# A change to a kernel

A Trainium2 kernel in raw Bass. Each change is traced through the code before it is run; then its result is given, and at the end why.

## The inputs

From the reference program:

~~~python
D_MODEL = 1024
BATCH = 1
SEQ = 1024
DEPTH = 1
DEC_BATCH = 1
DEC_SEQ = 512
PAST_LEN = 128
N_HEADS_M = 4
DH_M = 256
W_M = N_HEADS_M * DH_M
CHUNK = 64
N_HEADS_A = 16
N_KV_A = 4
GROUP_A = N_HEADS_A // N_KV_A
DH_A = 64
W_A = N_HEADS_A * DH_A
Q_BLOCK = 128
GRID_W = 64
AXIS_DIM = DH_A // 2
ROPE_THETA = 10000.0
EPS = 1e-6
SPLIT_SIZES = (W_M, W_M, W_M, W_M, W_M, 4 * N_HEADS_M,
               W_A, N_KV_A * DH_A, N_KV_A * DH_A, W_A, D_MODEL, D_MODEL)
N_IN_COLS = sum(SPLIT_SIZES)
kernel_name = "hybrid_mlstm_gqa_axial_encoder"
_drawn_inputs = setup_inputs
def setup_inputs(seed: int = 0) -> dict:
    key = jax.random.key(seed)
    ks = jax.random.split(key, 14)
    nrm = jax.random.normal
    x_prompt = nrm(ks[0], (BATCH, SEQ, D_MODEL), jnp.float32)
    x_sample = nrm(ks[1], (DEC_BATCH, DEC_SEQ, D_MODEL), jnp.float32)
    w_in = nrm(ks[2], (DEPTH, D_MODEL, N_IN_COLS), jnp.float32) * D_MODEL ** -0.5
    ib = 0.1 * nrm(ks[3], (DEPTH, 2, 1, N_HEADS_M), jnp.float32)
    fb = jnp.linspace(3.0, 6.0, N_HEADS_M, dtype=jnp.float32) + 0.1 * nrm(ks[4], (DEPTH, 2, 1, N_HEADS_M), jnp.float32)
    b_if = jnp.concatenate([ib, fb], axis=2)
    norm_pre = 1.0 + 0.05 * nrm(ks[5], (DEPTH, D_MODEL), jnp.float32)
    q_gain = 1.0 + 0.05 * nrm(ks[6], (DEPTH, DH_A), jnp.float32)
    k_gain = 1.0 + 0.05 * nrm(ks[7], (DEPTH, DH_A), jnp.float32)
    w_mo = nrm(ks[8], (DEPTH, W_M, D_MODEL), jnp.float32) * W_M ** -0.5
    w_ao = nrm(ks[9], (DEPTH, W_A, D_MODEL), jnp.float32) * W_A ** -0.5
    w_out = nrm(ks[10], (DEPTH, D_MODEL, D_MODEL), jnp.float32) * D_MODEL ** -0.5
    norm_final = 1.0 + 0.05 * nrm(ks[11], (D_MODEL,), jnp.float32)
    return {"x_prompt": x_prompt, "x_sample": x_sample, "w_in": w_in, "b_if": b_if,
            "norm_pre": norm_pre, "q_gain": q_gain, "k_gain": k_gain, "w_mo": w_mo,
            "w_ao": w_ao, "w_out": w_out, "norm_final": norm_final}
def setup_inputs(seed=0):
    import zlib
    import numpy as np
    out = dict(_drawn_inputs(seed))
    spreads = {}
    factors = {'q_gain': 8.0, 'k_gain': 8.0, 'w_ao': 2.946}
    for name, (base, spread) in spreads.items():
        noise = np.random.default_rng([zlib.crc32(name.encode()), seed]).standard_normal(out[name].shape)
        drawn = base * np.exp(spread * noise) if base else spread * noise
        out[name] = __import__('jax').numpy.asarray(drawn.astype(out[name].dtype))
    for name, factor in factors.items():
        out[name] = (out[name] * factor).astype(out[name].dtype)
    return out
~~~

## The kernel

This version passes the check below. Parts that the changes do not touch are left out, as marked.

~~~python
import concourse.bass as bass
from concourse import mybir
from contextlib import ExitStack
F32 = mybir.dt.float32
F32R = mybir.dt.float32r
ALU = mybir.AluOpType
ACT = mybir.ActivationFunctionType
AX = mybir.AxisListType
P = 128
D = 1024
SEQS = (1024, 512)
T = sum(SEQS)
TT = T // P
CH = 512
NCH = T // CH
KT = D // P
HM, DM = 4, 256
HA, KVA, DA = 16, 4, 64
GRP = HA // KVA
EPS = 1e-6
CREDIT = 1
W_M, W_A, W_KV = HM * DM, HA * DA, KVA * DA
# ... lines 23 to 28 left out
R_QM, R_OM, R_ZM, R_ZA, R_GM, R_END = 0, 2 * W_M, 3 * W_M, 4 * W_M, 4 * W_M + W_A, 4 * W_M + W_A + 2 * D
S_QA, S_KVA, S_VM, S_END = 0, W_A, W_A + 2 * W_KV, W_A + 2 * W_KV + W_M
UNIT = 512
CB = UNIT // P
NB = 6
NG = 12
QUADS = NG // 4
# ... lines 36 to 43 left out
    def sb(self, name, shape, dt=F32):
        return self.enter_context(self.nc.sbuf_tensor(f"{self.tag}_{name}", shape, dt))
    def pb(self, name, shape, dt=F32):
        return self.enter_context(self.nc.psum_tensor(f"{self.tag}_{name}", shape, dt))
    def sem(self, name):
        self.used.append(self.nc.alloc_semaphore(f"{self.tag}_{name}"))
        self.nc.gpsimd.sem_inc(self.used[-1], CREDIT)
        return self.used[-1]
    def sems(self, name, n):
        return [self.sem(f"{name}{i}") for i in range(n)]
# ... lines 54 to 60 left out
        self.act_hi = sc.sb("act_hi", [P, KT, T], F32R)
        self.act_lo = sc.sb("act_lo", [P, KT, T], F32R)
        self.w_hi = sc.sb("w_hi", [P, 2, KT, UNIT], F32R)
        self.w_lo = sc.sb("w_lo", [P, 2, KT, UNIT], F32R)
        self.raw = sc.sb("raw", [P, KT, UNIT])
        self.stage = sc.sb("stage", [P, QUADS, 4, CH])
        self.acc = [sc.pb(f"acc{b}", [P, CH]) for b in range(NB)]
        self.raw_loaded = sc.sem("raw_loaded")
        self.hi_split = sc.sems("hi_split", 2)
        self.lo_split = sc.sems("lo_split", 2)
        self.acc_full = sc.sems("acc_full", 2)
        self.evacuated = sc.sems("evacuated", NB)
        self.stored = sc.sems("stored", QUADS)
# ... lines 74 to 77 left out
        for _, late, kind, n in order:
# ... lines 79 to 87 left out
def load_unit(sp, g, w_cols, slot, pair, width=UNIT):
    sp.wait_ge(g.lo_split[1 - slot], CREDIT + KT * (pair + slot))
    sp.dma_start(g.raw[:, :, 0:width], w_cols).then_inc(g.raw_loaded, 16)
def split_hi_unit(nc, dve, g, slot, pair, width=UNIT):
# ... lines 92 to 95 left out
def split_lo_unit(nc, pool, g, slot, pair, width=UNIT):
# ... lines 97 to 100 left out
def product(nc, pe, out, stat_hi, stat_lo, mov_hi, mov_lo, before_k=None):
    for k in range(KT):
        if before_k:
            before_k(k)
        nc.tensor.matmul(out, stat_hi(k), mov_hi(k), start=(k == 0), stop=False)
        nc.tensor.matmul(out, stat_hi(k), mov_lo(k), start=False, stop=False)
        last = nc.tensor.matmul(out, stat_lo(k), mov_hi(k), start=False, stop=(k == KT - 1))
    return last
def multiply_unit(nc, pe, g, slot, pair, features, groups=NG, act_ready=None, before_group=None):
    for n in range(groups):
# ... lines 111 to 114 left out
        def before_k(k, n=n):
            if n == 0:
                pe.wait_ge(g.hi_split[slot], CREDIT + KT * pair + k + 1)
                pe.wait_ge(g.lo_split[slot], CREDIT + KT * pair + k + 1)
            if act_ready:
                act_ready(n, k)
        if features:
            c, cb = (n // CB, n % CB) if groups == NG else (n, 0)
# ... lines 123 to 130 left out
def drain_unit(nc, act, g, slot, pair, func, out_quad):
    unit = 2 * pair + slot
# ... lines 133 to 142 left out
def project(nc, x, w_in, norm_pre, p_feat, p_tok, gate_rows):
    with Scope(nc, "a") as sc:
        g = Gemm(sc)
        gain = sc.sb("gain", [P, D])
        ident = sc.sb("ident", [P, P])
        stat = sc.sb("stat", [P, 3, 4])
        flip = [sc.pb(f"flip{i}", [P, 4, P]) for i in range(2)]
        room = g.stage[:].rearrange("p a b c -> p (a b c)")
        xt = [room[:, j * D:(j + 1) * D] for j in range(3)]
        ht = [room[:, (3 + j) * D:(4 + j) * D] for j in range(3)]
        x_loaded = sc.sems("x_loaded", 3)
        gain_loaded = sc.sem("gain_loaded")
        ident_made = sc.sem("ident_made")
        squared = sc.sem("squared")
# ... lines 157 to 161 left out
        flipped_b = sc.sems("flipped_b", 3)
        act_hi_made = sc.sems("act_hi_made", 2)
        act_lo_made = sc.sems("act_lo_made", 2)
# ... lines 165 to 174 left out
        def over_pairs(eng, body):
            pair = 0
            for run in runs:
                if run[2] > 1:
                    with eng.Fori(0, run[2]) as i:
                        body(run, i + pair, i)
                else:
# ... lines 182 to 187 stand in the diff
                sp.dma_start(gain[:], norm_pre.to_broadcast([P, D])).then_inc(gain_loaded, 16)
                for j in range(3):
                    sp.dma_start(xt[j], x[j * P:(j + 1) * P, :]).then_inc(x_loaded[j], 16)
                sp.dma_start(g.raw[:], w_cols[:, :, runs[0][1]:runs[0][1] + UNIT]).then_inc(g.raw_loaded, 16)
                with sp.Fori(1, TT // 3) as i:
                    for j in range(3):
                        sp.wait_ge(flipped_b[j], CREDIT + i)
                        sp.dma_start(xt[j], x[bass.ds(i * 3 * P + j * P, P), :]).then_inc(x_loaded[j], 16)
# ... lines 196 to 204 left out
            def _(pool):
                make_identity(nc, pool, ident, ident_made)
                pool.wait_ge(g.raw_loaded, CREDIT + 16)
                for k in range(KT):
                    nc.gpsimd.tensor_copy(g.w_hi[:, 0, k, :], g.raw[:, k, :]).then_inc(g.hi_split[0], 1)
# ... lines 210 to 248 left out
            def _(act):
# ... lines 250 to 267 left out
                def body(run, pair, i):
                    features, _, _, func, at = run
                    for slot in range(2):
                        if features:
                            rows = p_feat[bass.ds(i * 2 * UNIT + at + slot * UNIT, UNIT), :]
                            rows = rows.rearrange("(b p) t -> p b t", p=P)
# ... lines 274 to 322 left out
HALF = 32
def prepare_gates(nc, gate_rows, b_if, neg_max, floor, a_cols):
    with Scope(nc, "g") as sc:
        rows = 2 * HALF
# ... lines 327 to 332 left out
        a_out, m_out, f_out = (sc.sb(n, [rows, T]) for n in ("a_out", "m_out", "f_out"))
        cols = sc.sb("cols", [P, HM, NDIR, TT])
        ident = sc.sb("ident", [P, P])
        flip = [sc.pb(f"flip{i}", [P, TT // 2, rows]) for i in range(2)]
        ident_made, zeroed, loaded, chain, acts = (sc.sem(n) for n in
                                                   ("ident_made", "zeroed", "loaded", "chain", "acts"))
        a_final, m_final, f_final, flipped, cols_made, stored = (sc.sem(n) for n in (
            "a_final", "m_final", "f_final", "flipped", "cols_made", "stored"))
        fwd, bwd = slice(0, HALF), slice(HALF, rows)
        seqs, at = [], 0
        for n in SEQS:
            seqs.append(slice(at, at + n))
# ... lines 345 to 350 stand in the diff
                sp.wait_ge(zeroed, CREDIT + 4)
                for d, r in ((0, 0), (1, HALF)):
                    sp.dma_start(i_raw[r:r + HM, :], src[d, 0]).then_inc(loaded, 16)
                    sp.dma_start(f_raw[r:r + HM, :], src[d, 1]).then_inc(loaded, 16)
                    sp.dma_start(i_bias[r:r + HM, :], b_v[d, 0].rearrange("(h o) -> h o", o=1)).then_inc(loaded, 16)
                    sp.dma_start(f_bias[r:r + HM, :], b_v[d, 1].rearrange("(h o) -> h o", o=1)).then_inc(loaded, 16)
                sp.wait_ge(m_final, CREDIT + 3)
                for d, r in ((0, HALF), (1, 0)):
                    sp.dma_start(neg_max[:, d, :], m_out[r:r + HM, :]).then_inc(stored, 16)
                sp.wait_ge(f_final, CREDIT + 3)
                for d, r in ((0, HALF), (1, 0)):
                    sp.dma_start(floor[:, d, :], f_out[r:r + HM, :]).then_inc(stored, 16)
                sp.wait_ge(cols_made, CREDIT + 4)
                sp.dma_start(a_cols.rearrange("h p d t -> p h d t"), cols[:]).then_inc(stored, 16)
                sp.wait_ge(stored, CREDIT + 16 * 5)
# ... lines 366 to 371 left out
            def _(dve):
                done = [0]
                def link(ins):
                    done[0] += 1
                    ins.then_inc(chain, 1)
# ... lines 377 to 431 left out
BLK = CH // P
# ... lines 433 to 437 left out
KQ_PIECES = [("k", 0), ("q", 0), ("k", 1), ("q", 1), ("k", 2), ("q", 2)]
# ... lines 439 to 462 left out
        for k, (engine, kind) in enumerate((("pe", "den"), ("act", "abs"), ("sp", "move"), ("dve", "invert"),
                                            ("sp", "keep"), ("sp", "spread"))):
# ... lines 465 to 482 left out
def mlstm(nc, p_feat, p_tok, neg_max, floor, a_cols, inverse, g_mem):
    with Scope(nc, "m") as sc:
# ... lines 485 to 500 left out
        w_hi = [sc.sb(f"w_hi{b}", [P, CH], F32R) for b in range(2)]
        w_lo = [sc.sb(f"w_lo{b}", [P, CH], F32R) for b in range(2)]
# ... lines 503 to 513 left out
        kq_loaded = sc.sems("kq_loaded", KQ_RING)
        v_loaded = sc.sem("v_loaded")
        nmax_loaded = sc.sems("nmax_loaded", NCH)
# ... lines 517 to 520 left out
        dec_made = sc.sems("dec_made", 2)
        weighed = sc.sems("weighed", 4)
# ... lines 523 to 525 left out
        floor_loaded = sc.sems("floor_loaded", NCH)
        max_made, inv_made, inv_stored = sc.sem("max_made"), sc.sem("inv_made"), sc.sem("inv_stored")
        norm_spread = sc.sems("norm_spread", NCH)
        scaled_part, scaled = sc.sem("scaled_part"), sc.sem("scaled")
        whi_made, wlo_made = sc.sems("whi_made", 2), sc.sems("wlo_made", 2)
        valued = sc.sems("valued", 2)
        out_read, out_made, out_stored = sc.sem("out_read"), sc.sem("out_made"), sc.sem("out_stored")
        wsum_count, n_w = {}, 0
        for n, (_, _, j, _) in enumerate(units):
            n_w += 1 if j is None else (3 if j < BLK - 1 else 2)
            wsum_count[n] = n_w
        WS = n_w
        def once_more(h):
            return not (isinstance(h, int) and h == 0)
        def piece(n, pc):
            return (slice(None), slice(None), slice(pc * CH, (pc + 1) * CH)) if n != "v" else \
                (slice(None), slice(pc * BLK, (pc + 1) * BLK), slice(None))
# ... lines 543 to 548 stand in the diff
                def step(kind, c, h):
                    t = slice(c * CH, (c + 1) * CH)
                    if kind == "load kq":
                        m, (name, pc) = c, KQ_PIECES[c]
                        if m >= KQ_RING:
# ... lines 554 to 556 left out
                        sp.dma_start(raw_kq[m % KQ_RING][:], feat(R_QM + (W_M if name == "k" else 0), h, pc))\
# ... lines 558 to 607 left out
            def _(pool):
# ... lines 609 to 615 left out
                def step(kind, n, h):
                    if kind == "v low":
                        pool.wait_ge(v_hi, CREDIT + h * NCH + n + 1)
                        cut = piece("v", n)
# ... lines 620 to 646 left out
            def _(act):
                def step(kind, n, h):
                    if kind == "kq high":
                        name, pc = KQ_PIECES[n]
# ... lines 651 to 774 left out
            def _(pe):
                def kq_before(c, s):
                    return {0: 2 if s < BLK else 3, 1: 4, 2: 6}[c]
                def step(kind, n, h):
                    if kind == "scores":
# ... lines 780 to 783 left out
                        for d in range(2):
                            nc.tensor.matmul(scr[n % 4][:], hi["k"][:, d, src], hi["q"][:, d, t], start=(d == 0), stop=False)
                            nc.tensor.matmul(scr[n % 4][:], hi["k"][:, d, src], lo["q"][:, d, t], start=False, stop=False)
                            ins = nc.tensor.matmul(scr[n % 4][:], lo["k"][:, d, src], hi["q"][:, d, t], start=False, stop=(d == 1))
                        ins.then_inc(scored, 1)
                    elif kind == "den":
                        pe.wait_ge(wsum_step, CREDIT + h * WS + wsum_count[FIRST[n + 1] - 1])
                        pe.wait_ge(abs_made, CREDIT + h * NCH + n)
                        for d in range(NDIR):
                            ins = nc.tensor.matmul(den[:, d, :], ones[:], wsum[n][:, d, :], start=True, stop=True)
                        ins.then_inc(den_full, 1)
                    elif kind == "values":
# ... lines 796 to 802 left out
                        for d in range(2):
# ... lines 804 to 806 left out
                            ins = nc.tensor.matmul(hout[:, d, :], lo["v"][:, s, f], w_hi[par][:], start=False, stop=last)
# ... lines 808 to 810 left out
QK = HA + KVA
# ... lines 812 to 815 left out
        for engine, tick, kind in (
                ("sp", -0.7, "load"), ("dve", 0.0, "tables"), ("act", 0.0, "square"), ("dve", 0.15, "sum squares"),
                ("act", 0.3, "root"), ("dve", 0.35, "cosine"), ("dve", 0.4, "invert"), ("pool", 0.3, "sine"),
                ("dve", 0.75, "add"), ("pool", 0.85, "normalise"), ("act", 1.1, "high"), ("dve", 1.3, "low"),
                ("pe", 1.5, "transpose"), ("act", 1.6, "empty"), ("dve", 1.8, "empty"), ("sp", 2.0, "store")):
            plan[engine].append((tick + b, kind, b))
    return plan
def rotate(nc, p_tok, rope, q_gain, k_gain, stacks, v_stacks):
    with Scope(nc, "r") as sc:
# ... lines 825 to 828 left out
        stat = [sc.sb(f"stat{b}", [P, 3, QK]) for b in range(2)]
# ... lines 830 to 833 left out
        gain = sc.sb("gain", [P, 2, 2, DA])
# ... lines 835 to 838 left out
        loaded = sc.sems("loaded", 2)
        squared, summed, eps_added, rooted, rstd_made = (sc.sem(n) for n in (
            "squared", "summed", "eps_added", "rooted", "rstd_made"))
# ... lines 842 to 844 left out
        flipped = sc.sems("flipped", BANKS)
        emptied = sc.sems("emptied", BANKS)
        stored = sc.sems("stored", 2)
        halves = "p h (a b c) -> p h a b c"
        plan = rotation_plan()
# ... lines 850 to 855 stand in the diff
                for n, src in enumerate((q_gain, k_gain)):
                    sp.dma_start(gain[:, n, 0, :], src.to_broadcast([P, DA])).then_inc(gain_loaded, 16)
                def step(kind, b, i):
                    t, rows = i * 2 + b, bass.ds(i * (2 * P) + b * P, P)
                    if kind == "load":
                        if not at_start(i):
                            sp.wait_ge(stacked, CREDIT + 3 * t - 3)
                        sp.dma_start(x[b][:], p_tok[rows, S_QA:S_VM].rearrange("p (h d) -> p h d", d=DA))\
                            .then_inc(loaded[b], 16)
                        sp.dma_start(trig[b][:], rope[rows].rearrange("p (s d) -> p s d", d=DA)).then_inc(loaded[b], 16)
                    elif kind == "store":
                        sp.wait_ge(emptied[BY_ACT - 1], CREDIT + t + 1)
                        sp.wait_ge(emptied[BANKS - 1], CREDIT + t + 1)
                        sp.dma_start(stacks[:, :, rows].rearrange("n p t -> p n t"), flat[b][:]).then_inc(stored[b], 16)
                        sp.dma_start(v_stacks[rows], vst[b][:].rearrange("p h s d -> p h (s d)")).then_inc(stored[b], 16)
                over_turns(sp, plan["sp"], step, TT // 2, 2)
                for b in range(2):
                    sp.wait_ge(stored[b], CREDIT + 32 * (TT // 2))
            @block.gpsimd
            def _(pool):
# ... lines 876 to 882 left out
                def step(kind, b, i):
                    t = i * 2 + b
                    if kind == "sine":
                        pool.wait_ge(tab_made, CREDIT + 4 * t + 4)
                        pool.wait_ge(squared, CREDIT + t + 1)
# ... lines 888 to 999 left out
HEADS_IT = 4
UIT = NU * HEADS_IT
NCI = HEADS_IT * NCH
FLIPS = 3
QUARTERS = 4
def keys_of(q_tile):
    at = 0
# ... lines 1007 to 1041 left out
    for slot in range(2):
# ... lines 1043 to 1048 left out
def attend(nc, p_feat, stacks, v_stacks, g_att):
    with Scope(nc, "t") as sc:
# ... lines 1051 to 1067 left out
        qk_loaded = sc.sems("qk_loaded", 2)
        vg_loaded = sc.sems("vg_loaded", 2)
        scored = sc.sem("scored")
        max_made = sc.sem("max_made")
        exp_made = sc.sems("exp_made", 2)
        inv_made = sc.sem("inv_made")
        normed = sc.sem("normed")
        flipped = sc.sems("flipped", 3)
        hi_made, lo_made = sc.sems("hi_made", FLIPS), sc.sems("lo_made", FLIPS)
        multiplied = sc.sem("multiplied")
        low_made = sc.sem("low_made")
        summed = sc.sem("summed")
        gated, stored = sc.sem("gated"), sc.sems("stored", 2)
        before, per_slot = [], [0, 0, 0]
        for m, u in enumerate(units):
            before.append(per_slot[m % 3])
            per_slot[m % 3] += len(u[4])
# ... lines 1085 to 1090 stand in the diff
                def step(kind, n, g):
                    first = isinstance(g, int) and g == 0
                    if kind == "load q and k":
                        s = n
                        if not first:
                            sp.wait_ge(scored, CREDIT + g * UIT - (1 - s) * (UIT // 2))
# ... lines 1097 to 1099 left out
                        for part in range(2):
                            sp.dma_start(k_t[s][:, part:part + 1, :].bitcast(F32),
                                         stacks[bass.ds(g + HA + part * KVA, 1)].rearrange("n p t -> p n t"))\
                                .then_inc(qk_loaded[s], 16)
                    elif kind == "load v and gate":
                        s = n
                        if not first:
                            sp.wait_ge(gated, CREDIT + g * NCI - (1 - s) * (NCI // 2))
                        v = v_stacks[:, bass.ds(g, 1), :].rearrange("(t p) o d -> p t (o d)", p=P)
                        sp.dma_start(v_t[s][:].bitcast(F32), v).then_inc(vg_loaded[s], 16)
                        rows = p_feat[bass.ds(g * (HEADS_IT * DA) + (R_ZA + 2 * s * DA), 2 * DA), :]
                        sp.dma_start(gate[s][:], rows.rearrange("(n p) t -> p n t", p=DA)).then_inc(vg_loaded[s], 16)
                    elif kind == "store":
                        hd, c = n // NCH, n % NCH
                        sp.wait_ge(gated, CREDIT + g * NCI + n + 1)
                        sp.dma_start(g_att[bass.ds(g * (HEADS_IT * DA) + hd * DA, DA), c * CH:(c + 1) * CH],
                                     att[n % 2][:]).then_inc(stored[n % 2], 16)
                over_turns(sp, plan["sp"], step, KVA, UIT)
                for b in range(2):
                    sp.wait_ge(stored[b], CREDIT + 16 * KVA * NCI // 2)
# ... lines 1120 to 1188 left out
            def _(pe):
                def step(kind, n, g):
                    if kind == "scores":
# ... lines 1192 to 1196 left out
                        for i in range(len(gs)):
                            keys = slice(first * P + i * CH, first * P + (i + 1) * CH)
                            for part in range(2):
                                ins = nc.tensor.matmul(scr[n % 2][:, i * CH:(i + 1) * CH],
                                                       q_t[s][:, hd % 2, q * P:(q + 1) * P],
                                                       k_t[s][:, part, keys], start=(part == 0), stop=(part == 1))
                        ins.then_inc(scored, 1)
                    elif kind == "transpose":
                        pe.wait_ge(normed, CREDIT + g * UIT + n + 1)
                        for i, x in enumerate(units[n][4]):
                            pe.wait_ge(lo_made[x % FLIPS], CREDIT + g * per_bank[x % FLIPS] + x // FLIPS)
                            for j in range(4):
                                ins = nc.tensor.transpose(flip[x % FLIPS][:, j, :],
                                                          prob[n % 3][:, (4 * i + j) * P:(4 * i + j + 1) * P], ident[:])
                            ins.then_inc(flipped[n % 3], 1)
                    elif kind == "values":
# ... lines 1213 to 1215 left out
                        if quarter == 0:
                            y = gs[-1]
                            pe.wait_ge(lo_made[y % FLIPS], CREDIT + g * per_bank[y % FLIPS] + y // FLIPS + 1)
                            pe.wait_ge(summed, CREDIT + g * NCI + ci)
                            if ci % (NCI // 2) == 0:
                                pe.wait_ge(vg_loaded[hd // 2], CREDIT + 32 * (g + 1))
                        for i in range(quarter * tiles // QUARTERS, (quarter + 1) * tiles // QUARTERS):
                            for part, pt in enumerate((pt_hi, pt_lo)):
                                ins = nc.tensor.matmul(out[:], v_t[hd // 2][:, first + i, :], pt[ci % 2][:, i, :],
                                                       start=(i == 0 and part == 0),
                                                       stop=(i == tiles - 1 and part == 1))
                        if quarter == QUARTERS - 1:
# ... lines 1228 to 1236 stand in the diff
        w_hi = sc.sb("w_hi", [P, 2, KT, UNIT], F32R)
# ... lines 1238 to 1331 stand in the diff
                        sp.dma_start(y[(t - 1) * P:t * P, :], yt[1 - b]).then_inc(y_stored[1 - b], 16)
                sp.wait_ge(normed, CREDIT + TT)
# ... lines 1334 to 1419 stand in the diff
                        .then_inc(mean_made, 1)
                    dve.wait_ge(root_made, CREDIT + t + 1)
                    nc.vector.reciprocal(stat[:, b, 3:4], stat[:, b, 2:3]).then_inc(rstd_made, 1)
                    dve.wait_ge(rstd_made, CREDIT + t + 1)
                    nc.vector.scalar_tensor_tensor(out=yt[b], in0=yt[b], scalar=stat[:, b, 3:4], in1=gain,
                                                   op0=ALU.mult, op1=ALU.mult).then_inc(normed, 1)
# ... lines 1426 to 1461 stand in the diff
    p_feat, p_tok = scratch("p_feat", R_END, T), scratch("p_tok", T, S_END)
    gate_rows = scratch("gate_rows", 4 * HM, T)
    neg_max, floor = scratch("neg_max", HM, NDIR, T), scratch("floor", HM, NDIR, T)
# ... lines 1465 to 1477 stand in the diff
    freqs = theta ** (-np.arange(0, DA // 2, 2, dtype=np.float32) / np.float32(DA // 2))
    out = np.zeros((T, 2, 2, 2, half), np.float32)
    for axis, at in enumerate((pos // grid_w, pos % grid_w)):
        angle = at.astype(np.float32)[:, None] * freqs.astype(np.float32)
        out[:, 0, axis, :] = np.cos(angle)[:, None]
        out[:, 1, axis, 0], out[:, 1, axis, 1] = -np.sin(angle), np.sin(angle)
    return out.reshape(T, 2 * DA)
def kernel(x_prompt, x_sample, w_in, b_if, norm_pre, q_gain, k_gain, w_mo, w_ao, w_out, norm_final):
    import numpy as np
    import concourse.bacc as bacc
    from concourse.bass_utils import run_bass_kernel_spmd
# ... lines 1489 to 1503 left out
~~~

## The check

Each version is built for the chip and then run in the instruction-level simulator with its race detector on. The run must end, and the outputs must be finite and agree with the reference within bounds. A version can fail by a data race, a semaphore race, a deadlock, NaN or inf, wrong values, a read of memory that it has not written, or a refusal by the build. The simulator fills memory that was never written with NaN and refuses most reads of bytes that still belong to an earlier tile.

## Change 1, to the kernel above

~~~diff
--- before.py
+++ after.py
@@ -182,6 +182,7 @@
                     body(run, pair, 0)
                 pair += run[2]
             return pair
+        nc.all_engine_barrier()
         with nc.Block() as block:
             @block.sync
             def _(sp):
@@ -345,6 +346,7 @@
             at += n
         src = gate_rows.rearrange("(d g h) t -> d g h t", d=2, g=2)
         b_v = b_if.rearrange("l d g h -> (l d) g h")
+        nc.all_engine_barrier()
         with nc.Block() as block:
             @block.sync
             def _(sp):
@@ -543,6 +545,7 @@
         def feat(row, h, c):
             v = p_feat[bass.ds(h * DM + row, DM), c * CH:(c + 1) * CH]
             return v.rearrange("(b p) t -> p b t", p=P)
+        nc.all_engine_barrier()
         with nc.Block() as block:
             @block.sync
             def _(sp):
@@ -850,6 +853,7 @@
         q_and_k = ((0, slice(0, HA)), (1, slice(HA, QK)))
         def at_start(i):
             return isinstance(i, int) and i == 0
+        nc.all_engine_barrier()
         with nc.Block() as block:
             @block.sync
             def _(sp):
@@ -1085,6 +1089,7 @@
         per_bank = [len(range(b, groups, FLIPS)) for b in range(FLIPS)]
         def place(m, i):
             return (slice(None), slice(4 * i, 4 * i + 4), slice((m % 4) * P, (m % 4 + 1) * P))
+        nc.all_engine_barrier()
         with nc.Block() as block:
             @block.sync
             def _(sp):
@@ -1228,9 +1233,9 @@
                             ins.then_inc(multiplied, 1)
                 pe.wait_ge(ident_made, CREDIT + 2)
                 over_turns(pe, plan["pe"], step, KVA, UIT)
-STAGES = 3
+QBUFS = 3
 ACT_PCS = KT // 2
-def finish(nc, x, p_feat, g_mem, g_att, w_mo, w_ao, w_out, norm_final, part, merged, y):
+def finish(nc, x, p_feat, g_mem, g_att, w_mo, w_ao, w_out, norm_final, part, y):
     with Scope(nc, "f") as sc:
         act_hi = sc.sb("act_hi", [P, KT, T], F32R)
         act_lo = sc.sb("act_lo", [P, KT, T], F32R)
@@ -1238,94 +1243,129 @@
         w_lo = sc.sb("w_lo", [P, 2, KT, UNIT], F32R)
         raw = sc.sb("raw", [P, KT // 2, UNIT])
         act_raw = [sc.sb(f"act_raw{b}", [P, 2, CH]) for b in range(2)]
-        add = [sc.sb(f"add{b}", [P, CH]) for b in range(2)]
-        stage = sc.sb("stage", [P, QUADS, 4, CH])
+        add = sc.sb("add", [P, 2, CH])
+        stage = sc.sb("stage", [P, QBUFS, 4, CH])
         stat = sc.sb("stat", [P, 2, 4])
         acc = [sc.pb(f"acc{b}", [P, CH]) for b in range(NB)]
-        room = stage[:].rearrange("p a b c -> p (a b c)")
-        xt = [room[:, j * D:(j + 1) * D] for j in range(2)]
-        yt = [room[:, (2 + j) * D:(3 + j) * D] for j in range(2)]
-        gain, junk = room[:, 4 * D:5 * D], room[:, 5 * D:6 * D]
+        xt = [a[:].rearrange("p a b -> p (a b)") for a in act_raw]
+        yt = [stage[:, 0, 2 * b:2 * b + 2, :].rearrange("p a b -> p (a b)") for b in range(2)]
+        gain = add[:].rearrange("p a b -> p (a b)")
         raw_loaded = sc.sem("raw_loaded")
         w_hi_made, w_lo_made = sc.sem("w_hi_made"), sc.sem("w_lo_made")
         act_loaded = sc.sems("act_loaded", 2)
         act_hi_made = sc.sem("act_hi_made")
         act_lo_made = sc.sems("act_lo_made", 2)
-        acc_full = sc.sems("acc_full", 2)
+        acc_full = sc.sem("acc_full")
         evacuated = sc.sems("evacuated", NB)
-        gate_loaded = sc.sems("gate_loaded", QUADS)
-        add_loaded, gated, stored = sc.sems("add_loaded", 2), sc.sem("gated"), sc.sems("stored", QUADS)
+        gate_loaded = sc.sems("gate_loaded", QBUFS)
+        add_loaded, gated, stored = sc.sems("add_loaded", 2), sc.sem("gated"), sc.sems("stored", QBUFS)
         x_loaded, gain_loaded = sc.sems("x_loaded", 2), sc.sem("gain_loaded")
         summed, squared, mean_made, root_made, rstd_made, normed = (sc.sem(n) for n in (
             "summed", "squared", "mean_made", "root_made", "rstd_made", "normed"))
         y_stored = sc.sems("y_stored", 2)
-        UNITS_F = 2 * STAGES
-        PIECES_F = NCH * ACT_PCS
         weights = (w_mo, w_ao, w_out)
-        sources = (g_mem, g_att, merged)
+        sources = (g_mem, g_att)
+        PER_STAGE = CB * 2 * NCH
+        QS = 2 * NCH
+        firsts = [(s, c, slot, j) for s in range(2) for c in range(NCH) for slot in range(2) for j in range(CB)]
+        seconds = [(t, h) for h in range(2) for t in range(BLK)] + [(t, h) for t in range(BLK, TT) for h in range(2)]
+        second_no = {th: len(firsts) + n for n, th in enumerate(seconds)}
+        def unit(n, ks=range(KT)):
+            return [("w", n, 0, k) for k in ks]
+        def chunk(s, c, pieces=range(ACT_PCS)):
+            return [("a", s, c, i) for i in pieces]
+        lower, upper = range(KT // 2), range(KT // 2, KT)
+        splits = (unit(0, lower) + chunk(0, 0, (0, 1)) + unit(0, upper) + chunk(0, 0, (2, 3)) + unit(1)
+                  + chunk(0, 1) + chunk(0, 2) + chunk(1, 0) + chunk(1, 1) + unit(2) + unit(3) + chunk(1, 2)
+                  + chunk(2, 0) + chunk(2, 1) + unit(4) + unit(5) + chunk(2, 2))
         def fview(ap):
             return ap.rearrange("(b p) t -> p b t", p=P)
+        def piece_no(s, c, i):
+            return (s * NCH + c) * ACT_PCS + i
+        def act_cut(c, i):
+            return (slice(None), slice(2 * i, 2 * i + 2), slice(c * CH, (c + 1) * CH))
+        def source(s, c, i):
+            if s < 2:
+                return act_raw[piece_no(s, c, i) % 2][:]
+            return stage[:, (2 * c + i // 2) % QBUFS, 2 * (i % 2):2 * (i % 2) + 2, :]
+        def when_done(eng, s, c):
+            eng.wait_ge(acc_full, CREDIT + s * PER_STAGE + (c + 1) * 2 * CB)
+        nc.all_engine_barrier()
         with nc.Block() as block:
             @block.sync
             def _(sp):
                 def load_half(n, h):
-                    s, slot = n // 2, n % 2
                     if 2 * n + h > 0:
                         sp.wait_ge(w_lo_made, CREDIT + (2 * n + h) * KT // 2)
-                    v = weights[s].rearrange("(k p) n -> p k n", p=P)
-                    sp.dma_start(raw[:], v[:, h * KT // 2:(h + 1) * KT // 2, slot * UNIT:(slot + 1) * UNIT])\
+                    v = weights[n // 2].rearrange("(k p) n -> p k n", p=P)
+                    sp.dma_start(raw[:], v[:, h * KT // 2:(h + 1) * KT // 2, n % 2 * UNIT:(n % 2 + 1) * UNIT])\
                         .then_inc(raw_loaded, 16)
-                def load_act(s, c):
-                    v = fview(sources[s])
-                    for i in range(ACT_PCS):
-                        pc = (s * NCH + c) * ACT_PCS + i
+                def load_act(s, c, pieces=range(ACT_PCS)):
+                    for i in pieces:
+                        pc = piece_no(s, c, i)
                         if pc >= 2:
                             sp.wait_ge(act_lo_made[pc % 2], CREDIT + pc // 2)
-                        sp.dma_start(act_raw[pc % 2][:], v[:, 2 * i:2 * i + 2, c * CH:(c + 1) * CH])\
+                        sp.dma_start(act_raw[pc % 2][:], fview(sources[s])[:, 2 * i:2 * i + 2, c * CH:(c + 1) * CH])\
                             .then_inc(act_loaded[pc % 2], 16)
+                def load_gate(qn):
+                    s, c, slot = qn // QS, qn % QS // 2, qn % 2
+                    row = R_GM + s * D + slot * UNIT
+                    sp.dma_start(stage[:, qn % QBUFS], fview(p_feat[row:row + UNIT, :])[:, :, c * CH:(c + 1) * CH])\
+                        .then_inc(gate_loaded[qn % QBUFS], 16)
+                def part_of(q):
+                    return fview(part[q % 2 * UNIT:(q % 2 + 1) * UNIT, :])[:, :, q // 2 * CH:(q // 2 + 1) * CH]
                 load_half(0, 0)
+                load_act(0, 0, (0, 1))
                 load_half(0, 1)
-                load_act(0, 0)
+                load_act(0, 0, (2, 3))
                 load_half(1, 0)
+                for q in range(QBUFS):
+                    load_gate(q)
+                load_half(1, 1)
                 load_act(0, 1)
                 load_act(0, 2)
-                for n in range(UNITS_F - 2):
-                    s, slot = n // 2, n % 2
-                    load_half(n + 1, 1)
-                    load_half(n + 2, 0)
-                    for c in range(NCH):
-                        if n:
-                            sp.wait_ge(stored[c], CREDIT + 16 * n)
-                        v = fview(p_feat[R_GM + s * D + slot * UNIT:R_GM + s * D + (slot + 1) * UNIT, :])
-                        sp.dma_start(stage[:, c], v[:, :, c * CH:(c + 1) * CH]).then_inc(gate_loaded[c], 16)
-                    for c in range(NCH):
-                        t = slice(c * CH, (c + 1) * CH)
-                        rows = slice(slot * UNIT, (slot + 1) * UNIT)
-                        if s == 1:
-                            if slot == 0 and c == 0:
-                                for q in range(QUADS):
-                                    sp.wait_ge(stored[q], CREDIT + 16 * 2)
-                            for j in range(4):
-                                m = (slot * NCH + c) * 4 + j
-                                if m >= 2:
-                                    sp.wait_ge(gated, CREDIT + 2 * NG + m - 1)
-                                at = slot * UNIT + j * P
-                                sp.dma_start(add[m % 2][:], part[at:at + P, t]).then_inc(add_loaded[m % 2], 16)
-                        sp.wait_ge(gated, CREDIT + n * NG + 4 * c + 4)
-                        dst = (part, merged)[s]
-                        sp.dma_start(fview(dst[rows, :])[:, :, t], stage[:, c]).then_inc(stored[c], 16)
-                        if slot == 1:
-                            if s == 1:
-                                sp.wait_ge(stored[c], CREDIT + 16 * 4)
-                            load_act(s + 1, c)
-                load_half(UNITS_F - 1, 1)
-                for q in range(QUADS):
-                    sp.wait_ge(stored[q], CREDIT + 16 * 4)
+                load_half(2, 0)
+                for q in range(QS):
+                    sp.wait_ge(gated, CREDIT + 4 * q + 4)
+                    sp.dma_start(part_of(q), stage[:, q % QBUFS]).then_inc(stored[q % QBUFS], 16)
+                    if q == 1:
+                        load_act(1, 0)
+                    if q == 3:
+                        load_act(1, 1)
+                    sp.wait_ge(stored[q % QBUFS], CREDIT + 16 * (q // QBUFS + 1))
+                    load_gate(q + QBUFS)
+                    if q == 4:
+                        load_half(2, 1)
+                        load_half(3, 0)
+                load_half(3, 1)
+                for q in range(QS):
+                    for j in range(4):
+                        m = 4 * q + j
+                        if m >= 2:
+                            sp.wait_ge(gated, CREDIT + PER_STAGE + m - 1)
+                        sp.dma_start(add[:, m % 2, :], part_of(q)[:, j, :]).then_inc(add_loaded[m % 2], 16)
+                    if q == 0:
+                        load_act(1, 2)
+                        load_half(4, 0)
+                    if q % 2 == 1:
+                        for n in (q - 1, q):
+                            if n + QBUFS < QS:
+                                for i in (2 * (n % 2), 2 * (n % 2) + 1):
+                                    pc = piece_no(2, n // 2, i)
+                                    sp.wait_ge(act_lo_made[pc % 2], CREDIT + pc // 2 + 1)
+                                load_gate(QS + n + QBUFS)
+                    if q == 4:
+                        load_half(4, 1)
+                        load_half(5, 0)
+                sp.wait_ge(gated, CREDIT + 2 * PER_STAGE)
                 sp.dma_start(gain, norm_final.to_broadcast([P, D])).then_inc(gain_loaded, 16)
+                load_half(5, 1)
                 for t in range(TT):
                     b = t % 2
-                    if t >= 2:
-                        sp.wait_ge(summed, CREDIT + t - 1)
+                    if t < 2:
+                        sp.wait_ge(act_lo_made[b], CREDIT + NCH * ACT_PCS)
+                    else:
+                        sp.wait_ge(squared, CREDIT + t - 1)
                     sp.dma_start(xt[b], x[t * P:(t + 1) * P, :]).then_inc(x_loaded[b], 16)
                     if t:
                         sp.wait_ge(normed, CREDIT + t)
@@ -1334,86 +1374,79 @@
                 sp.dma_start(y[(TT - 1) * P:, :], yt[(TT - 1) % 2]).then_inc(y_stored[(TT - 1) % 2], 16)
                 for b in range(2):
                     sp.wait_ge(y_stored[b], CREDIT + 16 * TT // 2)
-            def split_order(stage_no):
-                yield from (("w", 2 * stage_no, k) for k in range(KT))
-                if stage_no == 0:
-                    yield from (("a", 0, i) for i in range(ACT_PCS))
-                    yield from (("w", 1, k) for k in range(KT // 2))
-                    yield from (("a", c, i) for c in (1, 2) for i in range(ACT_PCS))
-                    yield from (("w", 1, k) for k in range(KT // 2, KT))
-                else:
-                    yield from (("a", c, i) for c in range(NCH) for i in range(ACT_PCS))
-                    yield from (("w", 2 * stage_no + 1, k) for k in range(KT))
             @block.gpsimd
             def _(pool):
-                for s in range(STAGES):
-                    for kind, n, k in split_order(s):
-                        if kind == "w":
-                            pool.wait_ge(w_hi_made, CREDIT + n * KT + k + 1)
-                            cut = (slice(None), n % 2, k, slice(None))
-                            nc.gpsimd.tensor_sub(w_lo[cut], raw[:, k % (KT // 2), :], w_hi[cut].bitcast(F32))\
-                                .then_inc(w_lo_made, 1)
-                        else:
-                            pc = (s * NCH + n) * ACT_PCS + k
-                            pool.wait_ge(act_hi_made, CREDIT + pc + 1)
-                            cut = (slice(None), slice(2 * k, 2 * k + 2), slice(n * CH, (n + 1) * CH))
-                            nc.gpsimd.tensor_sub(act_lo[cut], act_raw[pc % 2][:], act_hi[cut].bitcast(F32))\
-                                .then_inc(act_lo_made[pc % 2], 1)
+                for kind, s, c, k in splits:
+                    if kind == "w":
+                        pool.wait_ge(w_hi_made, CREDIT + s * KT + k + 1)
+                        cut = (slice(None), s % 2, k, slice(None))
+                        nc.gpsimd.tensor_sub(w_lo[cut], raw[:, k % (KT // 2), :], w_hi[cut].bitcast(F32))\
+                            .then_inc(w_lo_made, 1)
+                    elif (s, c) != (0, 0):
+                        pc = piece_no(s, c, k)
+                        pool.wait_ge(act_hi_made, CREDIT + pc + 1)
+                        nc.gpsimd.tensor_sub(act_lo[act_cut(c, k)], source(s, c, k),
+                                             act_hi[act_cut(c, k)].bitcast(F32)).then_inc(act_lo_made[pc % 2], 1)
             @block.scalar
             def _(act):
-                for s in range(STAGES):
-                    for kind, n, k in split_order(s):
-                        if kind == "w":
-                            act.wait_ge(raw_loaded, CREDIT + 16 * (2 * n + k // (KT // 2) + 1))
-                            if n >= 2:
-                                act.wait_ge(acc_full[n % 2], CREDIT + NG * (n // 2))
-                            nc.scalar.activation(w_hi[:, n % 2, k, :], raw[:, k % (KT // 2), :], ACT.Copy)\
-                                .then_inc(w_hi_made, 1)
+                for kind, s, c, k in splits:
+                    if kind == "w":
+                        act.wait_ge(raw_loaded, CREDIT + 16 * (2 * s + k // (KT // 2) + 1))
+                        if s >= 2 and k == 0:
+                            act.wait_ge(acc_full, CREDIT + s // 2 * PER_STAGE - (CB if s % 2 == 0 else 0))
+                        nc.scalar.activation(w_hi[:, s % 2, k, :], raw[:, k % (KT // 2), :], ACT.Copy)\
+                            .then_inc(w_hi_made, 1)
+                    else:
+                        pc = piece_no(s, c, k)
+                        if s < 2:
+                            act.wait_ge(act_loaded[pc % 2], CREDIT + 16 * (pc // 2 + 1))
                         else:
-                            pc = (s * NCH + n) * ACT_PCS + k
-                            act.wait_ge(act_loaded[pc % 2], CREDIT + 16 * (pc // 2 + 1))
-                            if s:
-                                act.wait_ge(acc_full[1], CREDIT + NG * (s - 1) + 4 * n + 4)
-                            cut = (slice(None), slice(2 * k, 2 * k + 2), slice(n * CH, (n + 1) * CH))
-                            nc.scalar.activation(act_hi[cut], act_raw[pc % 2][:], ACT.Copy).then_inc(act_hi_made, 1)
+                            act.wait_ge(gated, CREDIT + PER_STAGE + 4 * (2 * c + k // 2) + 4)
+                        if s:
+                            when_done(act, s - 1, c)
+                        nc.scalar.activation(act_hi[act_cut(c, k)], source(s, c, k), ACT.Copy).then_inc(act_hi_made, 1)
                 for t in range(TT):
                     b = t % 2
                     act.wait_ge(summed, CREDIT + t + 1)
-                    nc.scalar.activation(junk, yt[b], ACT.Square, accum_out=stat[:, b, 0:1]).then_inc(squared, 1)
+                    nc.scalar.activation(xt[b], yt[b], ACT.Square, accum_out=stat[:, b, 0:1]).then_inc(squared, 1)
                     act.wait_ge(mean_made, CREDIT + t + 1)
                     nc.scalar.activation(stat[:, b, 2:3], stat[:, b, 1:2], ACT.Sqrt).then_inc(root_made, 1)
             @block.vector
             def _(dve):
-                for n in range(UNITS_F - 2):
-                    s, slot = n // 2, n % 2
-                    for m in range(NG):
-                        c, j = m // 4, m % 4
-                        dve.wait_ge(gate_loaded[c], CREDIT + 16 * (n + 1))
-                        dve.wait_ge(acc_full[slot], CREDIT + NG * s + m + 1)
-                        ins = nc.vector.tensor_mul(stage[:, c, j, :], stage[:, c, j, :], acc[m % NB][:])\
-                            .then_inc(evacuated[m % NB], 1)
-                        if s == 0:
-                            dve.wait_ge(evacuated[m % NB], CREDIT + 2 * n + m // NB + 1)
-                            dve.sem_inc(gated, 1)
-                        else:
-                            a = slot * NG + m
-                            dve.wait_ge(add_loaded[a % 2], CREDIT + 16 * (a // 2 + 1))
-                            dve.wait_ge(evacuated[m % NB], CREDIT + 2 * n + m // NB + 1)
-                            nc.vector.tensor_add(stage[:, c, j, :], stage[:, c, j, :], add[a % 2][:]).then_inc(gated, 1)
+                for i in range(ACT_PCS):
+                    dve.wait_ge(act_hi_made, CREDIT + i + 1)
+                    nc.vector.tensor_sub(act_lo[act_cut(0, i)], source(0, 0, i), act_hi[act_cut(0, i)].bitcast(F32))\
+                        .then_inc(act_lo_made[i % 2], 1)
+                for m, (s, c, slot, j) in enumerate(firsts):
+                    qn = m // 4
+                    out = stage[:, qn % QBUFS, j, :]
+                    dve.wait_ge(gate_loaded[qn % QBUFS], CREDIT + 16 * (qn // QBUFS + 1))
+                    dve.wait_ge(acc_full, CREDIT + m + 1)
+                    nc.vector.tensor_mul(out, out, acc[m % NB][:]).then_inc(evacuated[m % NB], 1)
+                    if s == 0:
+                        dve.wait_ge(evacuated[m % NB], CREDIT + m // NB + 1)
+                        dve.sem_inc(gated, 1)
+                    else:
+                        a = m - PER_STAGE
+                        dve.wait_ge(add_loaded[a % 2], CREDIT + 16 * (a // 2 + 1))
+                        dve.wait_ge(evacuated[m % NB], CREDIT + m // NB + 1)
+                        nc.vector.tensor_add(out, out, add[:, a % 2, :]).then_inc(gated, 1)
                 dve.wait_ge(gain_loaded, CREDIT + 16)
+                pc = piece_no(2, 1, ACT_PCS - 1)
+                dve.wait_ge(act_lo_made[pc % 2], CREDIT + pc // 2 + 1)
                 for t in range(TT):
                     b = t % 2
                     dve.wait_ge(x_loaded[b], CREDIT + 16 * (t // 2 + 1))
                     if t >= 2:
                         dve.wait_ge(y_stored[b], CREDIT + 16 * (t // 2))
                     for h in range(2):
-                        m = 2 * t + h
-                        dve.wait_ge(acc_full[h], CREDIT + NG * 2 + t + 1)
+                        m = second_no[t, h]
+                        dve.wait_ge(acc_full, CREDIT + m + 1)
                         cols = slice(h * CH, (h + 1) * CH)
                         nc.vector.tensor_add(yt[b][:, cols], xt[b][:, cols], acc[m % NB][:]).then_inc(evacuated[m % NB], 1)
                     for h in range(2):
-                        m = 2 * t + h
-                        dve.wait_ge(evacuated[m % NB], CREDIT + 8 + m // NB + 1)
+                        m = second_no[t, h]
+                        dve.wait_ge(evacuated[m % NB], CREDIT + m // NB + 1)
                     dve.sem_inc(summed, 1)
                     dve.wait_ge(squared, CREDIT + t + 1)
                     nc.vector.tensor_scalar(stat[:, b, 1:2], stat[:, b, 0:1], 1.0 / D, EPS, ALU.mult, ALU.add)\
@@ -1426,36 +1459,30 @@
             @block.tensor
             def _(pe):
                 def act_ready(s, c, k):
-                    pc = (s * NCH + c) * ACT_PCS + k // 2
+                    pc = piece_no(s, c, k // 2)
                     pe.wait_ge(act_lo_made[pc % 2], CREDIT + pc // 2 + 1)
-                for n in range(UNITS_F - 2):
-                    s, slot = n // 2, n % 2
-                    for m in range(NG):
-                        c, cb = m // 4, m % 4
-                        if n or m >= NB:
-                            pe.wait_ge(evacuated[m % NB], CREDIT + 2 * n + m // NB)
-                        def before_k(k):
-                            if m == 0:
-                                pe.wait_ge(w_lo_made, CREDIT + n * KT + k + 1)
-                            if slot == 0 and cb == 0:
-                                act_ready(s, c, k)
-                        t, o = slice(c * CH, (c + 1) * CH), slice(cb * P, (cb + 1) * P)
-                        product(nc, pe, acc[m % NB][:], lambda k: w_hi[:, slot, k, o], lambda k: w_lo[:, slot, k, o],
-                                lambda k: act_hi[:, k, t], lambda k: act_lo[:, k, t], before_k)\
-                            .then_inc(acc_full[slot], 1)
-                for t in range(TT):
-                    for h in range(2):
-                        m = 2 * t + h
-                        pe.wait_ge(evacuated[m % NB], CREDIT + 8 + m // NB)
-                        def before_k(k):
-                            if t == 0:
-                                pe.wait_ge(w_lo_made, CREDIT + (4 + h) * KT + k + 1)
-                            if h == 0 and t % 4 == 0:
-                                act_ready(2, t // 4, k)
-                        o = slice(t * P, (t + 1) * P)
-                        product(nc, pe, acc[m % NB][:], lambda k: act_hi[:, k, o], lambda k: act_lo[:, k, o],
-                                lambda k: w_hi[:, h, k, :], lambda k: w_lo[:, h, k, :], before_k)\
-                            .then_inc(acc_full[h], 1)
+                for m, (s, c, slot, cb) in enumerate(firsts):
+                    if m >= NB:
+                        pe.wait_ge(evacuated[m % NB], CREDIT + m // NB)
+                    def before_k(k):
+                        if c == 0 and cb == 0:
+                            pe.wait_ge(w_lo_made, CREDIT + (2 * s + slot) * KT + k + 1)
+                        if slot == 0 and cb == 0:
+                            act_ready(s, c, k)
+                    t, o = slice(c * CH, (c + 1) * CH), slice(cb * P, (cb + 1) * P)
+                    product(nc, pe, acc[m % NB][:], lambda k: w_hi[:, slot, k, o], lambda k: w_lo[:, slot, k, o],
+                            lambda k: act_hi[:, k, t], lambda k: act_lo[:, k, t], before_k).then_inc(acc_full, 1)
+                for t, h in seconds:
+                    m = second_no[t, h]
+                    pe.wait_ge(evacuated[m % NB], CREDIT + m // NB)
+                    def before_k(k):
+                        if t == 0:
+                            pe.wait_ge(w_lo_made, CREDIT + (4 + h) * KT + k + 1)
+                        if h == 0 and t % BLK == 0:
+                            act_ready(2, t // BLK, k)
+                    o = slice(t * P, (t + 1) * P)
+                    product(nc, pe, acc[m % NB][:], lambda k: act_hi[:, k, o], lambda k: act_lo[:, k, o],
+                            lambda k: w_hi[:, h, k, :], lambda k: w_lo[:, h, k, :], before_k).then_inc(acc_full, 1)
 def encoder_layer(nc, x, w_in, b_if, norm_pre, q_gain, k_gain, w_mo, w_ao, w_out, norm_final, rope, y):
     def scratch(name, *shape):
         return nc.dram_tensor(name, shape, F32, kind="Internal").ap()
@@ -1465,13 +1492,13 @@
     a_cols = scratch("a_cols", HM, P, NDIR, TT)
     stacks, v_stacks = scratch("stacks", NST, P, T), scratch("v_stacks", T, KVA, P)
     g_mem, g_att = scratch("g_mem", W_M, T), scratch("g_att", W_A, T)
-    part, merged = scratch("part", D, T), scratch("merged", D, T)
+    part = scratch("part", D, T)
     project(nc, x, w_in, norm_pre, p_feat, p_tok, gate_rows)
     prepare_gates(nc, gate_rows, b_if, neg_max, floor, a_cols)
     mlstm(nc, p_feat, p_tok, neg_max, floor, a_cols, scratch("inverse", NDIR * CH), g_mem)
     rotate(nc, p_tok, rope, q_gain, k_gain, stacks, v_stacks)
     attend(nc, p_feat, stacks, v_stacks, g_att)
-    finish(nc, x, p_feat, g_mem, g_att, w_mo, w_ao, w_out, norm_final, part, merged, y)
+    finish(nc, x, p_feat, g_mem, g_att, w_mo, w_ao, w_out, norm_final, part, y)
 def rope_table(np):
     grid_w, half, theta = 64, DA // 4, 10000.0
     pos = np.concatenate([np.arange(n) for n in SEQS])
~~~

### Trace

1. Diff in order.
 - Six `nc.all_engine_barrier()` lines, one before each `nc.Block()` (project, prepare_gates, mlstm, rotate, attend, finish).
 - `STAGES` becomes `QBUFS = 3`; the `merged` DRAM tensor and argument go.
 - `add` becomes one `[P, 2, CH]` tensor; `stage` is `[P, QBUFS, 4, CH]`; `xt` aliases `act_raw`, `yt` aliases `stage[:, 0]`, `gain` aliases `add`; `junk` goes, Square writes `xt[b]`.
 - `acc_full` becomes one semaphore.
 - Group order becomes `firsts` (s, c, slot, j), then `seconds`; `splits` fixes the ScalarE and GpSimd order.
 - SP is rewritten; stage 2 reads merged data straight from `stage`.
 - DVE makes `act_lo` for chunk (0,0).
 - PE, ACT and pool loops follow; callers drop `merged`.

2. Numbers: KT=8, CB=4, NB=6, NCH=3, ACT_PCS=4, PER_STAGE=24, QS=6, BLK=4, TT=12. Space: `add` is 2x512 floats as before, `stage` 3x4x512 as before, the rest are views. No growth.

3. Barriers. Each stands after the semaphores are made and credited by `nc.gpsimd.sem_inc`, in straight-line code outside any Fori. They add order and remove none. Scope's entry and exit lines are left out; nothing printed conflicts.

4. Operands. `source` gives `[P, 2, 512]` either way, matching `act_cut`. DVE `tensor_sub` reads F32 SBUF views and writes F32R. GpSimd touches SBUF only. `tensor_mul` and `tensor_add` have one PSUM input each, as the Trainium skill requires for VectorE. `yt[b]` is 2x512 contiguous elements, 1024, like `xt` and `gain`.

5. Does SP's opening deadlock? Half 0 loads, pieces 0,1 load, half (0,1) waits `w_lo_made` 4, which pool reaches on unit 0 lower. Pieces 2,3 wait `act_lo_made[0]` and `[1]` at 1, made by DVE before its group loop. Half (1,0) waits 8, (1,1) waits 12, then pieces 4..11, then (2,0) at 16. `splits` runs unit 0 lower, pieces 0,1, unit 0 upper, pieces 2,3, unit 1, chunks (0,1), (0,2): the same arrival order. No cycle.

6. `act_lo_made` now has two incrementing engines. Could pool's piece 4 count before DVE's piece 2? Pool waits `act_hi_made` 5, ACT needs piece 4 loaded, and SP issues that only after `act_lo_made[0]` has 2, which are DVE's pieces 0 and 2. Piece 5 likewise follows 1 and 3. The chain orders the increments.

7. First-stage q loop.
 - q=0: `gated` 4, store, `stored[0]` 16, gate 3 into slot 0.
 - q=1: `gated` 8; `load_act(1, 0)` loads pieces 12..15. Piece 14 waits for piece 12's low half; ACT's `when_done(act, 0, 0)` is `acc_full` 8, already met.
 - q=3: `gated` 16, pieces 16..19 need `acc_full` 16, met.
 - q=4: `gated` 20; half (2,1) waits `w_lo_made` 20, and unit 2 needs `acc_full` 24-4=20. Groups 16..19 are the last of slot 0, so overwriting slot 0 is safe.
 - q=5: gate 8; half (3,1) waits 28, unit 3 needs `acc_full` 24.
 Every `part` store is awaited on `stored` before the second loop reads `part`.

8. Second loop. `add` m=0,1 load freely; m=2 waits `gated` 25, the add that used slot 0. Group 24 waits for unit 2 and pieces 12..15, and gate 6 is the third load of slot 0 (48).
 - q=0 then loads pieces 20..23; ACT reaches them after units 2 and 3, whose halves are all issued. Half (4,0) waits 32, unit 3 finished.
 - q=1: SP waits for pieces 24..27. ACT needs `gated` 28 and 32 and `acc_full` 32. PE's group 31 needs bank 1 emptied of group 25; DVE has add loads through a=7, so group 31 is reached without SP. Then gates 9 and 10 overwrite slots 0 and 1 after their readers finish.
 - q=3: pieces 28,29 need `gated` 36 and `acc_full` 40; group 39 needs group 33 emptied, available. Gate 11 overwrites slot 2, their source.
 - q=4: half (4,1) waits 36, unit 4 needs `acc_full` 44; adds through a=19 are loaded, enough to reach it. Half (5,0) waits 40.
 - q=5: a=20..23 use gate 11, `gate_loaded[2]` 64.
 No cycle.

9. Is the merged mapping right? Piece i of chunk c reads slot `(2 * c + i // 2) % 3`, rows `2 * (i % 2)` onward. For c=1, i=2: slot 0, holding qn=9, that is c=1 with weight slot 1, features 512 up, k=4,5. Agrees. Chunk 2 uses slots 1 and 2 (qn 10, 11), never slot 0, and waits `gated` 44 and 48 plus `acc_full` 48.

10. `yt` overwrites slot 0, last read by pieces 30 and 31. DVE waits `act_lo_made[1]` 16, piece 31. Is piece 30 covered, its increment being on the other semaphore? Both are pool instructions; the Trainium skill (GPSIMD page) has each core finish its share of one before starting the next, and completion needs all eight, so piece 31 complete means piece 30 read. ACT's reads precede through `act_hi_made` 32.

11. `xt` overwrites `act_raw`: SP waits `act_lo_made[b]` 12, exactly pieces 0..23. `gain` overwrites `add` after `gated` 48. From t=2, x waits `squared` t-1, so Square's write into `xt[b]` is finished, itself behind `summed` and both DVE reads.

12. `seconds` order: h=0 t=0..3 are groups 48..51, h=1 are 52..55. DVE at t=0 needs 48 and 52. PE issues through 53 with only `firsts` evacuations; 54 needs bank 0 emptied of 48, done at t=0. t=2 needs 50 and 54; t=3 needs 51 and 55 (55 needs 49). Per bank the evacuation order is 48 before 54, 49 before 55, so the counts `m // NB + 1` are exact. Groups 56 on alternate as DVE reads them. The single `acc_full` counts issue order; the Trainium skill says matmuls complete in program order, so `m + 1` names group m.

13. Output tail: t=1 stores y0 on `normed` 1; DVE t=2 waits `y_stored[0]` 16. The last store and both final waits (16*6) agree. DMA semaphores: each slot's next load follows the consumer of the previous one, so no two loads share a count in flight.

14. Weighing. The riskiest new access is `yt` over `stage[:, 0]`, closed by `dve.wait_ge(act_lo_made[pc % 2], CREDIT + pc // 2 + 1)` with pool's order; next is merged data kept in slots while gates 9..11 reload, closed by SP's wait on both pieces. No fault was found; what remains is the unprinted Scope code beside the barriers. The forecast is a pass.

Verdict before the run: it passes the check (chance of passing: 85 in 100).

### Result

The version passed the check.

## Why change 1 passed

A near version failed with a semaphore race:

~~~text
SemaphoreRace: DVE (I-16341) waits for semaphore $105 f_act_hi_made >= 2, which can be met by Pool (I-15694) (incremented it to 1), Activation (I-16103) (incremented it to 2) and also by Activation (I-16103) (incremented it to 2), Activation (I-16105) (incremented it to 3): on hardware the wait may pass after either.
~~~

From that version to this one:

~~~diff
--- before.py
+++ after.py
@@ -183,4 +183,5 @@
                 pair += run[2]
             return pair
+        nc.all_engine_barrier()
         with nc.Block() as block:
             @block.sync
@@ -346,4 +347,5 @@
         src = gate_rows.rearrange("(d g h) t -> d g h t", d=2, g=2)
         b_v = b_if.rearrange("l d g h -> (l d) g h")
+        nc.all_engine_barrier()
         with nc.Block() as block:
             @block.sync
@@ -544,4 +546,5 @@
             v = p_feat[bass.ds(h * DM + row, DM), c * CH:(c + 1) * CH]
             return v.rearrange("(b p) t -> p b t", p=P)
+        nc.all_engine_barrier()
         with nc.Block() as block:
             @block.sync
@@ -851,4 +854,5 @@
         def at_start(i):
             return isinstance(i, int) and i == 0
+        nc.all_engine_barrier()
         with nc.Block() as block:
             @block.sync
@@ -1086,4 +1090,5 @@
         def place(m, i):
             return (slice(None), slice(4 * i, 4 * i + 4), slice((m % 4) * P, (m % 4 + 1) * P))
+        nc.all_engine_barrier()
         with nc.Block() as block:
             @block.sync
@@ -1286,4 +1291,5 @@
         def when_done(eng, s, c):
             eng.wait_ge(acc_full, CREDIT + s * PER_STAGE + (c + 1) * 2 * CB)
+        nc.all_engine_barrier()
         with nc.Block() as block:
             @block.sync
~~~

The place that could most easily have broken is the first wait on a credited semaphore. `sem` raises each new semaphore with `self.nc.gpsimd.sem_inc(self.used[-1], CREDIT)`, on Pool, and every wait counts from `CREDIT`. In `finish`, DVE now opens with `dve.wait_ge(act_hi_made, CREDIT + i + 1)`, which for i=0 is a wait for 2, while ACT increments `act_hi_made`.

The near version lacks only the barriers. Its message says DVE's wait for `f_act_hi_made >= 2` can be met by Pool's increment to 1 plus Activation's I-16103, or by Activation's I-16103 and I-16105. In the second case the credit has not arrived and the wait passes only after two ACT increments. Both sets contain I-16103, so this wait cannot pass before an ACT increment; the fault reported is that two different sets of increments can meet it.

`nc.all_engine_barrier()` before `with nc.Block() as block:` in `finish` puts the credit before any increment or wait inside the block, so 2 can only mean the credit and one ACT increment. The deciding rule, that a wait must not be reachable by different sets of increments, comes from the message. The other five barriers order the credits of the other scopes likewise; the printed message names only `finish`.

The trace in hindsight. Step 3 held the decisive line and noted that each barrier stands after the credits, but concluded only that the barriers "add order and remove none"; it never asked whether Pool's credit precedes the first increments, so the real risk was passed over. Step 4's "one PSUM input each" is false for `nc.vector.tensor_add(out, out, add[:, a % 2, :])`, which has none; the limit of at most one PSUM input is still kept. Step 6 tested two incrementing engines on `act_lo_made` and left out Pool's credit as a third source; its conclusion holds with the barrier. Step 14's "The riskiest new access is `yt` over `stage[:, 0]`" is false: the near run failed at DVE's first wait on `act_hi_made`. Step 3 and the closing doubt rested on left-out Scope lines. The simulator pass settles, for its checks, the doubts over deadlock and slot reuse in steps 5 to 12; it settles nothing about a chip.

To carry over. When a semaphore gets a starting credit from one engine and a change adds or moves a wait on it on another engine, check that each increment the wait does not count is ordered after the wait or after the increments it counts, the credit among them.
